# A change to a kernel

A Trainium2 kernel in Tile for eight cores. Each change is traced through the code before it is run; then its result is given, and at the end why.

## The inputs

From the reference program:

~~~python
D_MODEL = 1024
BATCH = 1
SEQ = 1024
DEPTH = 2
N_A = DEPTH // 2
N_B = DEPTH - N_A
HEAD_DIM = 64
N_HEADS = D_MODEL // HEAD_DIM
N_META = 16
BLOCK = 128
PAD = BLOCK - N_META
D_DECAY_LORA = max(32, int(round(1.8 * D_MODEL ** 0.5 / 32)) * 32)
D_AAA_LORA = max(32, int(round(1.8 * D_MODEL ** 0.5 / 32)) * 32)
D_MV_LORA = max(32, int(round(1.3 * D_MODEL ** 0.5 / 32)) * 32)
D_GATE_LORA = max(32, int(round(0.6 * D_MODEL ** 0.8 / 32)) * 32)
D_FF = int(math.ceil(8 * D_MODEL / 3 / 256)) * 256
CONV_WIDTH = 3
GN_EPS = 64e-5
RMS_EPS = 1e-6
kernel_name = "yoco_rwkv7_stickbreaking_hybrid"
~~~

The reference program's inputs, by name, type and shape, before any split over the cores:

~~~text
x: bfloat16 [1, 1024, 1024]
meta_tokens: bfloat16 [16, 1024]
norm_mix_g: bfloat16 [2, 1024]
norm_ffn_g: bfloat16 [2, 1024]
ffn_up: bfloat16 [2, 1024, 5632]
ffn_conv_w: bfloat16 [2, 3, 5632]
ffn_conv_b: bfloat16 [2, 5632]
ffn_down: bfloat16 [2, 2816, 1024]
rw_mix: bfloat16 [1, 6, 1024]
rw_wr: bfloat16 [1, 1024, 1024]
rw_wk: bfloat16 [1, 1024, 1024]
rw_wv: bfloat16 [1, 1024, 1024]
rw_wo: bfloat16 [1, 1024, 1024]
rw_w0: bfloat16 [1, 1024]
rw_w1: bfloat16 [1, 1024, 64]
rw_w2: bfloat16 [1, 64, 1024]
rw_a0: bfloat16 [1, 1024]
rw_a1: bfloat16 [1, 1024, 64]
rw_a2: bfloat16 [1, 64, 1024]
rw_g1: bfloat16 [1, 1024, 160]
rw_g2: bfloat16 [1, 160, 1024]
rw_kk: bfloat16 [1, 1024]
rw_ka: bfloat16 [1, 1024]
rw_rk: bfloat16 [1, 16, 64]
rw_lnx_g: bfloat16 [1, 1024]
rw_lnx_b: bfloat16 [1, 1024]
rw_v0: bfloat16 [0, 1024]
rw_v1: bfloat16 [0, 1024, 32]
rw_v2: bfloat16 [0, 32, 1024]
kv_norm_g: bfloat16 [1024]
sb_wk: bfloat16 [1024, 1024]
sb_wv: bfloat16 [1024, 1024]
sb_wq: bfloat16 [1, 1024, 1024]
sb_wo: bfloat16 [1, 1024, 1024]
final_norm_g: bfloat16 [1024]
~~~

## The kernel

This version passes the check below. Parts that the changes do not touch are left out, as marked.

~~~python
from contextlib import ExitStack
import numpy as np
import concourse.bass as bass
from concourse import mybir
from concourse.kernels.custom_comms.mesh import tile_mesh_alltoall_device, tile_mesh_allgather_device
AF = mybir.ActivationFunctionType
OP = mybir.AluOpType
BF = mybir.dt.bfloat16
HF = mybir.dt.float16
F32 = mybir.dt.float32
G8 = [list(range(8))]
L, D, NM, T, NC_ = 1040, 1024, 16, 130, 8
E0 = T + 4
E1 = T + 2
FF, F2 = 2816, 5632
C = 64
NCH = 17
LP = NCH * C
NPAIR = 9
LN2 = float(np.log(2.0))
GN_EPS, RMS_EPS = 64e-5, 1e-6
def input_shard_spec():
    ax = ("core_a", "core_b", "hbm")
    return {
        "rw_kk": (None, ax),
        "rw_ka": (None, ax),
        "rw_rk": (None, ax, None),
        "rw_lnx_g": (None, ax),
        "rw_lnx_b": (None, ax),
    }
# ... lines 31 to 33 left out
    same = (p // 64) == (c // 64)
# ... lines 35 to 38 left out
    bones = same.astype(np.float32)
# ... lines 40 to 50 left out
def kernel(tc, ins, outs):
    nc = tc.nc
    V, A, P, PE = nc.vector, nc.scalar, nc.gpsimd, nc.tensor
# ... lines 54 to 56 left out
    def evac(out, in_):
        flip[0] ^= 1
        if flip[0]:
            A.copy(out, in_)
        else:
            V.tensor_copy(out, in_)
# ... lines 63 to 65 left out
    wpool = tc.sbuf_pool(name="wpool", bufs=12)
    with cpool as cp, wpool as wp:
        def slab_rows(w2d, k0, n=4, gate=None, gate_fn=None):
            t = wp.tile([128, 4, 1024], BF, name="slab", tag="slab")
            if gate is not None:
                (gate_fn or P.tensor_copy)(t[0:1, 0, 0:1], gate)
            nc.sync.dma_start(out=t[:, 0:n, :], in_=w2d[k0 * 128:(k0 + n) * 128, :].rearrange("(k p) n -> p k n", p=128))
            return t
        def slab_cols(w2d, c0):
            t = wp.tile([128, 8, 512], BF, name="slabc", tag="slab")
            nc.sync.dma_start(out=t[:], in_=w2d[:, c0:c0 + 512].rearrange("(k p) n -> p k n", p=128))
            return t
        def two(w2d, gate=None, gate_fn=None):
            return [slab_rows(w2d, 0, gate=gate, gate_fn=gate_fn), slab_rows(w2d, 4)]
        def ksl(slabs, kt, m):
            return slabs[kt // 4][:, kt % 4, m * 128:(m + 1) * 128]
        cst = cp.tile([128, cnp.shape[1]], HF, name="cst")
        A.dma_start(out=cst[:, 0:128], in_=cdram[:, 0:128])
        A.preload_act_table_set("natural_log_exp_and_others")
        def cc(name):
            o, n = coff[name]
            return cst[:, o:o + n]
        ident = cc("ident")
        identb = cp.tile([128, 128], BF, name="identb")
        V.tensor_copy(identb[:], ident)
        ones = cp.tile([128, 128], BF, name="ones")
        V.memset(ones[:], 1.0)
        mb = cp.tile([128, E0], BF, name="mb")
        V.memset(mb[:], 1.0)
        V.memset(mb[:, 0:2], 0.0)
        epsr = cp.tile([128, 1], F32, name="epsr")
        V.memset(epsr[:], RMS_EPS)
        epsg = cp.tile([128, 1], F32, name="epsg")
        V.memset(epsg[:], GN_EPS)
        bkk = cp.tile([128, 1], F32, name="bkk")
        V.memset(bkk[:], 10.0 * LN2)
        H = cp.tile([128, 8, E0], F32, name="H")
        VT = cp.tile([128, 112], F32, name="VT")
        CV = [cp.tile([128, 4, 44], F32, name=f"CV{i}") for i in range(2)]
        YG = cp.tile([128, 4 + LP], HF, name="YG")
# ... lines 106 to 108 left out
        rcv = {}
        for nme in "kvrg":
            rcv[nme] = rp.tile([128, LP], HF, name=f"r_{nme}")
            P.memset(rcv[nme][:, L:LP], 0.0)
        rwa = rp.tile([128, 2, LP], HF, name="r_wa")
# ... lines 114 to 116 left out
        AR = p1.tile([128, 2, LP], BF, name="AR")
        ARc = AR[:].rearrange("p a (c s) -> p a c s", s=C)
        PP = p1.tile([128, NCH, C + 1], F32, name="PP")
        aF = p1.tile([128, NCH, C], HF, name="aF")
        bt = p1.tile([128, NCH, C], BF, name="bt")
        kt = p1.tile([128, NCH, C], BF, name="kt")
        bh = p1.tile([128, NCH, C], HF, name="bh")
        kh = p1.tile([128, NCH, C], HF, name="kh")
        bvb = p1.tile([128, LP], HF, name="bvb")
        SS = p1.tile([128, NCH + 1, C], HF, name="SS")
        SBD = p1.tile([128, NCH, 128], HF, name="SBD")
        GT = p1.tile([128, NCH, 128], HF, name="GT")
# ... lines 129 to 132 left out
        pieces = [(0, 512), (512, 512), (1024, 64)]
        ET = mybir.EngineType
        with tc.sbuf_pool(name="p0", bufs=1) as sp, tc.psum_pool(name="q0", bufs=8) as pp, tc.manual_schedule(engines={ET.PE, ET.Activation, ET.DVE, ET.SP}):
            def bank(dt=F32):
                return pp.tile([128, 512 if dt is F32 else 1024], dt, name="bk", tag="bk")
            xa = sp.tile([128, 1024], BF, name="xa")
            xm = sp.tile([22, 1024], BF, name="xm")
            offx = nc.s_assert_within(pid * T - 20 * s1, 0, 890, skip_runtime_bounds_check_because="core 0 starts at 0, core 7 at 890")
            xin = ins["x"][0]
            vA = sp.tile([64, 128], BF, name="vA")
            vB = sp.tile([37, 128], BF, name="vB")
# ... lines 144 to 148 left out
            w1t = sp.tile([128, 8, 64], BF, name="w1t")
            a1t = sp.tile([128, 8, 64], BF, name="a1t")
            g1t = sp.tile([128, 8, 160], BF, name="g1t")
            w2t = sp.tile([65, 1024], BF, name="w2t")
            a2t = sp.tile([65, 1024], BF, name="a2t")
            g2a = sp.tile([128, 1024], BF, name="g2a")
            g2b = sp.tile([32, 1024], BF, name="g2b")
# ... lines 156 to 166 left out
            def vec(nm, r0, n):
                nc.sync.dma_start(out=vB[r0:r0 + n, :], in_=ins[nm][:].flatten().rearrange("(r p) -> r p", p=128))
# ... lines 169 to 171 left out
            for nm, r0, n in (("norm_ffn_g", 0, 16), ("kv_norm_g", 16, 8), ("final_norm_g", 24, 8)):
                vec(nm, r0, n)
            wv.append(slab_rows(ins["rw_wv"][0], 4))
            nc.sync.dma_start(out=g2a[:], in_=ins["rw_g2"][0, 0:128, :])
            nc.sync.dma_start(out=g2b[:], in_=ins["rw_g2"][0, 128:160, :])
            cvr = sp.tile([88, 2, 2, 128], BF, name="cvr")
            for l in range(2):
                nc.sync.dma_start(out=cvr[:, l, 0, :], in_=ins["ffn_conv_w"][l, 0:2, :].flatten().rearrange("(r p) -> r p", p=128))
                nc.sync.dma_start(out=cvr[0:44, l, 1, :], in_=ins["ffn_conv_w"][l, 2, :].rearrange("(r p) -> r p", p=128))
                nc.sync.dma_start(out=cvr[44:88, l, 1, :], in_=ins["ffn_conv_b"][l, :].rearrange("(r p) -> r p", p=128))
            P.memset(kh[:], 1.0)
            P.memset(kh[:, :, 0:1], 0.0)
# ... lines 184 to 189 left out
            vt = sp.tile([128, 64], F32, name="vt")
            vtb = sp.tile([128, 64], BF, name="vtb")
# ... lines 192 to 194 left out
            sq = sp.tile([128, 1024], BF, name="sq")
            ss = sp.tile([128, 2], F32, name="ss")
            V.memset(ss[:], 1.0)
            A.activation(sq[:], xa[:], AF.Square, accum_out=ss[:, 0:1])
            nm_ = sp.tile([22, 1024], HF, name="nm_")
            V.scalar_tensor_tensor(nm_[:], xm[:], 1.0, xm[:], OP.mult, OP.mult, accum_out=ss[0:22, 1:2])
            rs = sp.tile([128, 2], F32, name="rs")
            A.activation(rs[:], ss[:], AF.Ln, scale=1.0 / D, bias=epsr[:])
            A.activation(rs[:], rs[:], AF.Exp, scale=-0.5)
            na = sp.tile([128, 1024], HF, name="na")
            V.tensor_scalar(na[:], xa[:], rs[:, 0:1], None, OP.mult)
            V.tensor_scalar(nm_[:], xm[:], rs[0:22, 1:2], None, OP.mult)
            def vb(i, n, k=8):
                return vtb[:, i:i + k].unsqueeze(2).to_broadcast([128, k, n])
            xpn = sp.tile([128, 8, 154], HF, name="xpn")
            V.memset(xpn[:, :, 0:4], 0.0)
            b2 = bank(HF)
            for k in range(8):
                PE.transpose(b2[:, k * 22:(k + 1) * 22], nm_[:, k * 128:(k + 1) * 128], ident[0:22, 0:22])
            for q in range(2):
                b = bank(HF)
                for k in range(4 * q, 4 * q + 4):
                    PE.transpose(b[:, (k % 4) * 128:(k % 4 + 1) * 128], na[:, k * 128:(k + 1) * 128], ident)
                if q == 0:
                    V.tensor_tensor(xpn[:, 0:4, 20:148], b[:, 0:512].rearrange("p (k t) -> p k t", k=4), vb(0, 128, 4), OP.mult)
                else:
                    for k in range(4, 8):
                        A.activation(xpn[:, k, 20:148], b[:, (k % 4) * 128:(k % 4 + 1) * 128], AF.Copy, scale=vt[:, k:k + 1])
            b2v = b2[:, 0:176].rearrange("p (k t) -> p k t", k=8)
            V.tensor_tensor(xpn[:, :, 148:154], b2v[:, :, 0:6], vb(0, 6), OP.mult)
            V.tensor_tensor(xpn[:, :, 4:20], b2v[:, :, 6:22], vb(0, 16), OP.mult)
            off = 20 * s1
            ng = sp.tile([128, 8, T], HF, name="ng")
            dx = sp.tile([128, 8, T], HF, name="dx")
            V.tensor_copy(ng[:], xpn[:, :, bass.ds(off + 4, T)])
            V.tensor_tensor(dx[:], xpn[:, :, bass.ds(off + 3, T)], ng[:], OP.subtract)
            def mix_tile():
                return sp.tile([128, 8, T], HF, name="mx", tag="mx", bufs=4)
            def mixed_v(i):
                m = mix_tile()
                for k in range(8):
                    V.scalar_tensor_tensor(m[:, k, :], dx[:, k, :], vt[:, 16 + 8 * i + k:17 + 8 * i + k], ng[:, k, :], OP.mult, OP.add)
                return m
            def mixed_a(i):
                m = mix_tile()
                for k in range(8):
                    A.activation(m[:, k, :], dx[:, k, :], AF.Copy, scale=vt[:, 16 + 8 * i + k:17 + 8 * i + k])
                V.tensor_tensor(m[:], m[:], ng[:], OP.add)
                return m
            def mixed_p(i):
                m = mix_tile()
                P.tensor_tensor(m[:], dx[:], vb(16 + 8 * i, T), OP.mult)
                P.tensor_tensor(m[:], m[:], ng[:], OP.add)
                return m
            sndt = [wp.tile([128, 4096], HF, name="slabh", tag="slab") for _ in range(2)]
            snd = {}
            swa = sndt[0][:, 0:16 * T].rearrange("p (a k t) -> p a k t", k=8, a=2)
            for i, nme in enumerate("krvg"):
                o = 16 * T if i == 0 else (i - 1) * 8 * T
                snd[nme] = sndt[1 if i else 0][:, o:o + 8 * T].rearrange("p (k t) -> p k t", k=8)
            def a2a(nme):
                tile_mesh_alltoall_device(tc, by8(rcv[nme]), snd[nme], replica_groups=G8)
            xg = mixed_p(5)
            xw = mixed_v(1)
            xaa = mixed_a(4)
            b = bank()
            for k in range(8):
                PE.matmul(b[0:64, 0:T], w1t[:, k, :], xw[:, k, :], start=(k == 0), stop=(k == 7))
            b2 = bank()
            for k in range(8):
                PE.matmul(b2[0:64, 0:T], a1t[:, k, :], xaa[:, k, :], start=(k == 0), stop=(k == 7))
            tw = sp.tile([65, T], HF, name="tw")
            ta = sp.tile([65, T], HF, name="ta")
            V.memset(tw[64:65, :], 1.0)
            V.memset(ta[64:65, :], 1.0)
            A.activation(tw[0:64, :], b[0:64, 0:T], AF.Tanh)
            A.copy(ta[0:64, :], b2[0:64, 0:T])
            xk = mixed_v(2)
            for ia, (nme, w2, tt, sc) in enumerate((("w", w2t, tw, -0.5 * float(np.exp(-0.5))), ("a", a2t, ta, -0.5))):
                tmp = sp.tile([128, 8, T], F32, name="tmp", bufs=2)
# ... lines 275 to 283 left out
            for k in range(8):
                PE.matmul(b[:, 0:T], g1t[:, k, 0:128], xg[:, k, :], start=(k == 0), stop=(k == 7))
            b2 = bank()
            for k in range(8):
                PE.matmul(b2[0:32, 0:T], g1t[:, k, 128:160], xg[:, k, :], start=(k == 0), stop=(k == 7))
            tg1 = sp.tile([128, T], HF, name="tg1")
            tg2 = sp.tile([32, T], HF, name="tg2")
            A.activation(tg1[:], b[:, 0:T], AF.Tanh, scale=0.5)
            A.activation(tg2[:], b2[0:32, 0:T], AF.Tanh, scale=0.5)
            A.preload_act_table_set("natural_log_exp_and_others")
            P.tensor_scalar(tg1[:], tg1[:], 0.5, 0.5, OP.mult, OP.add)
# ... lines 295 to 297 left out
            def proj(dst, slabs, src, g0=0, g1=3):
                for g in range(g0, g1):
                    m0, n = 3 * g, min(3, 8 - 3 * g)
                    b = bank()
                    for j in range(n):
                        for k in range(8):
                            PE.matmul(b[:, j * T:(j + 1) * T], ksl(slabs, k, m0 + j), src[:, k, :], start=(k == 0), stop=(k == 7))
                    evac(dst[:, m0:m0 + n, :], b[:, 0:n * T].rearrange("p (m t) -> p m t", m=n))
            proj(snd["k"], wk, xk)
            a2a("k")
            xpr = sp.tile([128, 8, 154], BF, name="xpr")
            P.memset(xpr[:, :, 0:4], 0.0)
            b = bank(BF)
            for k in range(8):
                PE.transpose(b[:, k * 128:(k + 1) * 128], xa[:, k * 128:(k + 1) * 128], identb[:])
            b2 = bank(BF)
            for k in range(8):
                PE.transpose(b2[:, k * 22:(k + 1) * 22], xm[:, k * 128:(k + 1) * 128], identb[0:22, 0:22])
            A.copy(xpr[:, :, 20:148], b[:].rearrange("p (k t) -> p k t", k=8))
            b2v = b2[:, 0:176].rearrange("p (k t) -> p k t", k=8)
            A.copy(xpr[:, :, 148:154], b2v[:, :, 0:6])
            A.copy(xpr[:, :, 4:20], b2v[:, :, 6:22])
            P.tensor_copy(H[:], xpr[:, :, bass.ds(off, E0)])
            b = bank(BF)
# ... lines 322 to 324 left out
            cum = wp.tile([128, 2048], F32, name="slabf", tag="slab")[:, 0:LP]
            Pinv = wp.tile([128, 2048], F32, name="slabf", tag="slab")[:, 0:LP].rearrange("p (c s) -> p c s", s=C)
            rn = wp.tile([128, 2048], F32, name="slabf", tag="slab")[:, 0:LP]
            hb = wp.tile([128, 4096], HF, name="slabh", tag="slab")
# ... lines 329 to 335 left out
            kam = sp.tile([128, 2], F32, name="kam")
# ... lines 337 to 342 left out
            k2 = sp.tile([128, NCH, C], HF, name="k2")
            V.memset(fl(k2)[:, L:LP], 0.0)
            V.tensor_tensor(by8(fl(k2)), by8(rcv["k"]), by8(fl(t1)), OP.mult)
            ksq = bt
            A.activation(fl(ksq), rcv["k"][:], AF.Square, scale=kkv)
            V.tensor_tensor(Ph, Pinv, PP[:, :, C:C + 1].to_broadcast([128, NCH, C]), OP.mult)
            proj(snd["v"], wv, xv, 0, 1)
            for o, n in pieces:
                b = bank()
                PE.matmul(b[:, 0:n], cc("bones"), fl(ksq)[:, o:o + n], start=True, stop=True)
                V.tensor_scalar(rn[:, o:o + n], b[:, 0:n], 1e-24, float(2.0 ** 20), OP.max, OP.mult)
            A.activation(rn, rn, AF.Ln)
# ... lines 355 to 358 left out
            a2a("v")
            V.scalar_tensor_tensor(kkn.rearrange("p c s -> p (c s)"), rcv["k"][:], kkv, rn, OP.mult, OP.mult)
            V.tensor_tensor(by8(nbf), by8(kknf), by8(rwa[:, 1, :]), OP.mult)
            V.tensor_tensor(aF[:], kkn, PP[:, :, 0:C], OP.mult)
            V.tensor_tensor(bt[:], nb, Pinv, OP.mult)
            A.copy(ARc[:, 0], aF[:])
            P.tensor_tensor(bh[:], nb, Ph, OP.mult)
            for g in range(3):
                m0, n = 3 * g, min(3, 8 - 3 * g)
                b = bank()
                for j in range(n):
                    PE.matmul(b[:, j * T:(j + 1) * T], g2a[:, (m0 + j) * 128:(m0 + j + 1) * 128], tg1[:], start=True, stop=False)
                    PE.matmul(b[:, j * T:(j + 1) * T], g2b[:, (m0 + j) * 128:(m0 + j + 1) * 128], tg2[:], start=False, stop=True)
                A.copy(snd["g"][:, m0:m0 + n, :], b[:, 0:n * T].rearrange("p (m t) -> p m t", m=n))
            a2a("g")
            V.tensor_tensor(ARc[:, 1], rv["r"], PP[:, :, 1:C + 1], OP.mult)
            for l in range(2):
                b = bank(BF)
                PE.transpose(b[:, 0:88], cvr[:, l, 0, :], identb[0:88, 0:88])
                PE.transpose(b[:, 88:176], cvr[:, l, 1, :], identb[0:88, 0:88])
                A.copy(CV[l][:], b[:, 0:176].rearrange("p (a m) -> p a m", a=4))
            P.tensor_tensor(ch(bvb), rv["r"], k2[:], OP.mult)
            brk = p1.tile([128, 128], HF, name="brk")
            V.tensor_scalar(brk[:], cc("bones"), rkv, None, OP.mult)
            mones = p1.tile([128, 128], HF, name="mones")
            V.tensor_scalar(mones[:], cc("bones"), 1.0 / 64, None, OP.mult)
            wo0 = two(ins["rw_wo"][0], rcv["g"][0:1, 0:1], A.copy)
        with ExitStack():
            np_ = [128] * 8 + [64]
            flat = lambda t: t[:].rearrange("p c s -> p (c s)")
            btf, ktf, bhf, khf, aFf = flat(bt), flat(kt), flat(bh), flat(kh), flat(aF)
            with tc.sbuf_pool(name="p1b", bufs=5) as st, tc.psum_pool(name="q1b", bufs=8) as pp:
                def b1(dt=F32):
                    return pp.tile([128, 512 if dt is F32 else 1024], dt, name="b1", tag="b1")
                def b2(i=None):
                    return [pp.tile([128, 512], F32, name="b2", tag="b1") for _ in range(2)]
                load = {"A": 0.0, "V": 0.0}
                def ev(out, in_, cols):
                    ca, cv = load["A"] + cols * 0.83 + 190, load["V"] + cols * 1.04 + 130
                    if ca <= cv:
                        load["A"] = ca
                        A.copy(out, in_)
                    else:
                        load["V"] = cv
                        V.tensor_copy(out, in_)
                def scan_chunk(c, TM, UW):
                    par = c % 2
                    rs_ = slice(64 * par, 64 * par + 64)
                    if c < NCH - 1:
                        b = b1()
                        for h in range(2):
                            hs = slice(64 * h, 64 * h + 64)
                            PE.matmul(b[hs, 0:64], TM[rs_, 2, hs], UW[rs_, h, 0:64], start=True, stop=False, skip_group_check=True)
                            PE.matmul(b[hs, 0:64], TM[rs_, 3, hs], TM[rs_, 0, hs], start=False, stop=False, skip_group_check=True)
                        PE.matmul(b[:, 0:64], GT[:, c, :], SS[:, c, :], start=False, stop=True, skip_group_check=True)
                        V.scalar_tensor_tensor(SS[:, c + 1, :], SS[:, c, :], PP[:, c, C:C + 1], b[:, 0:64], OP.mult, OP.add)
                        load["V"] += 200
                    P.tensor_copy(SBD[0:64, c, 0:64], SS[0:64, c, :])
                    P.tensor_copy(SBD[64:128, c, 64:128], SS[64:128, c, :])
                def finish(g, y):
                    o, n = pieces[g]
                    mu = b1()
                    PE.matmul(mu[:, 0:n], mones[:], y[:, 0:n], start=True, stop=True)
                    V.tensor_tensor(y[:, 0:n], y[:, 0:n], mu[:, 0:n], OP.subtract)
                    y2 = st.tile([128, 512], BF, name="y2", bufs=1)
                    A.activation(y2[:, 0:n], y[:, 0:n], AF.Square)
                    yield
                    bb = b1()
                    PE.matmul(bb[:, 0:n], brk[:], bvb[:, o:o + n], start=True, stop=True)
                    bo = st.tile([128, 512], HF, name="bo", bufs=1)
                    V.tensor_tensor(bo[:, 0:n], bb[:, 0:n], rcv["v"][:, o:o + n], OP.mult)
                    va = b1()
                    PE.matmul(va[:, 0:n], mones[:], y2[:, 0:n], start=True, stop=True)
                    rs2 = st.tile([128, 512], F32, name="rs2", bufs=1)
                    A.activation(rs2[:, 0:n], va[:, 0:n], AF.Ln, bias=epsg[:])
                    rs3 = st.tile([128, 512], HF, name="rs3", bufs=1)
                    A.activation(rs3[:, 0:n], rs2[:, 0:n], AF.Exp, scale=-0.5)
                    yield
                    V.scalar_tensor_tensor(y[:, 0:n], y[:, 0:n], lgv, rs3[:, 0:n], OP.mult, OP.mult)
                    V.scalar_tensor_tensor(y[:, 0:n], bo[:, 0:n], lbv, y[:, 0:n], OP.add, OP.add)
                    P.tensor_tensor(YG[:, 4 + o:4 + o + n], y[:, 0:n], rcv["g"][:, o:o + n], OP.mult)
                ys = [None] * 3
                def pair(p):
                    n = np_[p]
                    t0 = 128 * p
                    nch = n // 64
                    idn = ident[0:n, 0:n]
                    MK = st.tile([128, 2, 512], HF, name="MK", bufs=7)
                    MA = st.tile([128, 2, 128], HF, name="MA", bufs=4)
                    b = b2()
                    bA = b1()
                    for h in range(2):
                        hs = slice(64 * h, 64 * h + 64)
                        ar = AR[hs, :, t0:t0 + n]
                        bv = b[h][0:n, :].rearrange("p (a t) -> p a t", a=4)
                        PE.matmul(bv[:, 0:2, 0:n], btf[hs, t0:t0 + n], ar, start=True, stop=True)
                        PE.matmul(bv[:, 2:4, 0:n], ktf[hs, t0:t0 + n], ar, start=True, stop=True)
                    mk4 = MK[:].rearrange("p h (a t) -> p h a t", a=4)
                    mskv = cc("mask")[:, 0:512].rearrange("p (a t) -> p a t", a=4)
                    for h in range(2):
                        V.tensor_tensor(mk4[0:n, h, :, 0:n], b[h][0:n, :].rearrange("p (a t) -> p a t", a=4)[:, :, 0:n], mskv[0:n, :, 0:n], OP.mult)
                    bAs = [bA, b1()]
                    for h in range(2):
                        hs = slice(64 * h, 64 * h + 64)
                        PE.matmul(bAs[h][0:n, 0:n], AR[hs, 0, t0:t0 + n], btf[hs, t0:t0 + n], start=True, stop=True)
                        V.tensor_tensor(MA[0:n, h, 0:n], bAs[h][0:n, 0:n], cc("mask")[0:n, 512:512 + n], OP.mult)
                    load["V"] += 1800
                    mk = [[MK[0:n, h, o:o + n] for o in range(0, 512, 128)] + [MA[0:n, h, 0:n]] for h in range(2)]
                    yield
                    TM = st.tile([128, 4, 128], HF, name="TM", bufs=7)
                    b = b1(HF)
                    for i, src in enumerate((rcv["v"][:, t0:t0 + n], aFf[:, t0:t0 + n], bhf[:, t0:t0 + n], khf[:, t0:t0 + n])):
                        PE.transpose(b[0:n, i * 128:(i + 1) * 128], src, ident)
                    ev(TM[0:n], b[0:n, 0:512].rearrange("p (a c) -> p a c", a=4), 512)
                    full = n == 128
                    def npev(b, lo, hi):
                        t = st.tile([128, 2, 320], HF, name="NP", bufs=10)
                        if full:
                            for h in range(2):
                                ev(t[:, h, lo:hi], b[h][:, lo:hi], hi - lo)
                        else:
                            for h in range(2):
                                for o in range(lo, 256, 128):
                                    ev(t[0:n, h, o:o + n], b[h][0:n, o:o + n], n)
                                ev(t[0:n, h, 256:320], b[h][0:n, 256:320], 64)
                        return t
                    b = b2()
                    for h in range(2):
                        PE.matmul(b[h][0:n, 0:n], mk[h][0], mk[h][4], start=True, stop=True)
                        PE.matmul(b[h][0:n, 128:128 + n], mk[h][4], mk[h][0], start=True, stop=True)
                        PE.matmul(b[h][0:n, 256:320], idn, cc("i64")[0:n, :], start=True, stop=False)
                        for o in range(0, n, 64):
                            PE.matmul(b[h][0:n, 256:320], idn, mk[h][0][:, o:o + 64], start=False, stop=(o + 64 == n))
                    cur = npev(b, 0, 320)
                    yield
                    for it in range(1, 5):
                        b = b2()
                        last = it == 4
                        for h in range(2):
                            Pm, PT, TT = cur[0:n, h, 0:n], cur[0:n, h, 128:128 + n], cur[0:n, h, 256:320]
                            o = 128 if last else 0
                            PE.matmul(b[h][0:n, o:o + n], PT, Pm, start=True, stop=True)
                            if full and not last:
                                PE.matmul(b[h][:, 128:320], Pm, cur[:, h, 128:320], start=True, stop=False, skip_group_check=True)
                            else:
                                if not last:
                                    PE.matmul(b[h][0:n, 128:128 + n], Pm, PT, start=True, stop=True)
                                PE.matmul(b[h][0:n, 256:320], Pm, TT, start=True, stop=False, skip_group_check=True)
                            PE.matmul(b[h][0:n, 256:320], idn, TT, start=False, stop=True, skip_group_check=True)
                        cur = npev(b, 128 if last else 0, 320)
                        yield
                    b = b2()
                    TF = st.tile([128, 2, 128], HF, name="TF", bufs=4)
                    Xv = st.tile([128, 2, 64], HF, name="Xv", bufs=4)
                    UW = st.tile([128, 2, 128], HF, name="UW", bufs=7)
                    for h in range(2):
                        Pm, TT = cur[0:n, h, 128:128 + n], cur[0:n, h, 256:320]
                        PE.matmul(b[h][0:n, 0:64], Pm, TT, start=True, stop=False)
                        PE.matmul(b[h][0:n, 0:64], idn, TT, start=False, stop=True)
                        PE.matmul(b[h][0:n, 128:192], mk[h][2], TM[0:n, 0, 64 * h:64 * h + 64], start=True, stop=True)
                    for h in range(2):
                        V.tensor_tensor(TF[0:n, h, 0:n].rearrange("p (a t) -> p a t", t=64), b[h][0:n, 0:64].unsqueeze(1).to_broadcast([n, n // 64, 64]), cc("bones")[0:n, 0:n].rearrange("p (a t) -> p a t", t=64), OP.mult)
                    load["V"] += 500
                    for h in range(2):
                        ev(Xv[0:n, h, :], b[h][0:n, 128:192], 64)
                    yield
                    b = b1()
                    for h in range(2):
                        o = h * 128
                        PE.matmul(b[0:n, o:o + 64], TF[0:n, h, 0:n], Xv[0:n, h, :], start=True, stop=True)
                        PE.matmul(b[0:n, o + 64:o + 128], TF[0:n, h, 0:n], TM[0:n, 1, 64 * h:64 * h + 64], start=True, stop=True)
                    ev(UW[0:n, :, :], b[0:n, 0:256].rearrange("p (a t) -> p a t", a=2), 256)
                    yield
                    if 2 * p < NCH - 1:
                        b = b2()
                        for par in range(2):
                            rs_ = slice(64 * par, 64 * par + 64)
                            for h in range(2):
                                hs = slice(64 * h, 64 * h + 64)
                                PE.matmul(b[par][hs, 0:64], UW[rs_, h, 64:128], TM[rs_, 2, hs], start=True, stop=True)
                        for h in range(2):
                            hs = slice(64 * h, 64 * h + 64)
                            for par in range(2):
                                ev(GT[hs, 2 * p + par, hs], b[par][hs, 0:64], 64)
                    bq = b1()
                    for h in range(2):
                        hs = slice(64 * h, 64 * h + 64)
                        PE.matmul(bq[hs, 0:n], UW[0:n, h, 64:128], mk[h][1], start=True, stop=True)
                    Qt = st.tile([128, 128], HF, name="Qt", bufs=7)
                    V.tensor_tensor(Qt[:, 0:n], bq[:, 0:n], AR[:, 1, t0:t0 + n], OP.add)
                    load["V"] += 260
                    yield
                    for c in range(2 * p, 2 * p + nch):
                        scan_chunk(c, TM, UW)
                        yield
                    g = p // 4
                    if p % 4 == 0:
                        ys[g] = st.tile([128, 512], HF, name="ysb", bufs=3)
                    b = b1()
                    o = (p % 4) * 128
                    for h in range(2):
                        hs = slice(64 * h, 64 * h + 64)
                        PE.matmul(b[hs, 0:n], UW[0:n, h, 0:64], mk[h][1], start=True, stop=False, skip_group_check=True)
                        PE.matmul(b[hs, 0:n], TM[0:n, 0, hs], mk[h][3], start=False, stop=False, skip_group_check=True)
                    for j in range(nch):
                        PE.matmul(b[:, 64 * j:64 * j + 64], SBD[:, 2 * p + j, :], Qt[:, 64 * j:64 * j + 64], start=False, stop=(j == nch - 1), skip_group_check=True)
                    ev(ys[g][:, o:o + n], b[:, 0:n], n)
                    if p % 4 == 3 or p == NPAIR - 1:
                        yield
                        yield from finish(g, ys[g])
                live, nxt, tick = [], 0, 0
                while live or nxt < NPAIR:
                    if nxt < NPAIR and tick % 2 == 0:
                        live.append(pair(nxt))
                        nxt += 1
                    tick += 1
                    for gen in list(live):
                        try:
                            next(gen)
                        except StopIteration:
                            live.remove(gen)
        p1stack.close()
        rstack.close()
        def a2a_tokens(sp, src_ap, ne, name):
            snd = sp.tile([128, 8, ne], HF, name="snd" + name)
            V.tensor_copy(snd[:], src_ap)
            r = sp.tile([128, 8, ne], HF, name="rcv" + name)
            tile_mesh_alltoall_device(tc, r[:], snd[:], replica_groups=G8)
            return r
        def windows(buf, start, ne):
            a = buf[:, start:start + ne].unsqueeze(1).to_broadcast([128, 8, ne])
            return bass.AP(a.tensor, a.offset, [a.ap[0], [T, 8], [1, ne]])
        def add_proj(sp, bank, slabs, src, hv, ne):
            for g in range(3):
                m0, n = 3 * g, min(3, 8 - 3 * g)
                b = bank()
                for j in range(n):
                    for k in range(8):
                        PE.matmul(b[:, j * ne:(j + 1) * ne], ksl(slabs, k, m0 + j), src[:, k, :], start=(k == 0), stop=(k == 7))
                V.tensor_tensor(hv[:, m0:m0 + n, :], hv[:, m0:m0 + n, :], b[:, 0:n * ne].rearrange("p (m t) -> p m t", m=n), OP.add)
        def rstd(sp, bank, hv, ne):
            b = bank()
            sq = sp.tile([128, 8, E0], BF, name="sqn")
            for q in range(2):
                A.activation(sq[:, 4 * q:4 * q + 4, 0:ne], hv[:, 4 * q:4 * q + 4, :], AF.Square)
                for k in range(4 * q, 4 * q + 4):
                    PE.matmul(b[:, 0:ne], ones[:], sq[:, k, 0:ne], start=(k == 0), stop=(k == 7))
            r = sp.tile([128, E0], F32, name="rstd")
            A.activation(r[:, 0:ne], b[:, 0:ne], AF.Ln, scale=1.0 / D, bias=epsr[:])
            A.activation(r[:, 0:ne], r[:, 0:ne], AF.Exp, scale=-0.5)
            return r
        def normed(out, hv, r, gi, ne):
            for k in range(8):
                V.scalar_tensor_tensor(out[:, k, :], hv[:, k, :], VT[:, gi + k:gi + k + 1], r[:, 0:ne], OP.mult, OP.mult)
        def ffn(lay, hv, ne, mask):
            no = ne - 2
            up, dn = ins["ffn_up"][lay], ins["ffn_down"][lay]
            cb = {}
            for i in (0, 5, 6, 1, 7, 2, 8, 3, 9, 4, 10):
                cb[i] = slab_cols(up, 512 * i)
            dsl = [slab_rows(dn, 4 * i, min(4, 22 - 4 * i)) for i in range(6)]
            with tc.sbuf_pool(name="ff", bufs=1) as sp, tc.psum_pool(name="fq", bufs=5) as pp:
                def bank():
                    return pp.tile([128, 512], F32, name="bk", tag="bk")
# ... lines 623 to 625 left out
                hn = sp.tile([128, 8, ne], HF, name="hn")
                normed(hn, hv, r, 16 + 8 * lay, ne)
                act = sp.tile([128, 22, no], HF, name="act")
                acc = [pp.tile([128, 512], F32, name=f"acc{i}", bufs=1) for i in range(3)]
                w = CV[lay]
                def conv(m):
                    b = bank()
                    for k in range(8):
                        PE.matmul(b[:, 0:ne], cb[m // 4][:, k, (m % 4) * 128:(m % 4) * 128 + 128], hn[:, k, :], start=(k == 0), stop=(k == 7))
                    t = sp.tile([128, no], F32, name="cv", bufs=6)
                    A.activation(t[:], b[:, 2:ne], AF.Identity, scale=w[:, 2, m:m + 1], bias=w[:, 3, m:m + 1])
                    V.scalar_tensor_tensor(t[:], b[:, 1:ne - 1], w[:, 1, m:m + 1], t[:], OP.mult, OP.add)
                    V.scalar_tensor_tensor(t[:], b[:, 0:no], w[:, 0, m:m + 1], t[:], OP.mult, OP.add)
                    return t
                for i in range(22):
                    tg = conv(i)
                    tv = conv(22 + i)
                    sg = sp.tile([128, no], F32, name="sg", bufs=4)
                    A.activation(sg[:], tg[:], AF.Silu)
                    V.tensor_tensor(act[:, i, :], sg[:], tv[:], OP.mult)
                    for m in range(8):
                        PE.matmul(acc[m // 3][:, (m % 3) * no:(m % 3) * no + no], dsl[i // 4][:, i % 4, m * 128:(m + 1) * 128], act[:, i, :], start=(i == 0 and m % 3 == 0), stop=(i == 21), skip_group_check=True)
                ho = hv[:, :, 2:ne]
                for g in range(3):
# ... lines 650 to 652 left out
        with tc.sbuf_pool(name="w0", bufs=1) as sp, tc.psum_pool(name="w0q", bufs=4) as pp:
            bank = lambda: pp.tile([128, 512], F32, name="bk", tag="bk")
            yr = a2a_tokens(sp, windows(YG, 0, E0), E0, "y")
            add_proj(sp, bank, wo0, yr, H, E0)
        h2 = ffn(0, H, E0, None)
        wsb = {"k": two(ins["sb_wk"]), "v": two(ins["sb_wv"]), "q": two(ins["sb_wq"][0])}
        rstack = ExitStack()
        rp = rstack.enter_context(tc.sbuf_pool(name="rcv1", bufs=1))
        rcv = {n: rp.tile([128, L], HF, name=f"r1_{n}") for n in "kvq"}
        with tc.sbuf_pool(name="qk", bufs=1) as sp, tc.psum_pool(name="qkp", bufs=4) as pp:
            bank = lambda: pp.tile([128, 512], F32, name="bk", tag="bk")
            ho = h2[:, :, 2:E1]
            r = rstd(sp, bank, ho, T)
            xkv = sp.tile([128, 8, T], HF, name="xkv")
            xq = sp.tile([128, 8, T], HF, name="xq")
            normed(xkv, ho, r, 32, T)
            normed(xq, ho, r, 8, T)
            for nme, src in (("k", xkv), ("q", xq), ("v", xkv)):
                dst = sp.tile([128, 8, T], HF, name="s1" + nme)
                for g in range(3):
# ... lines 673 to 678 left out
                    if nme == "q":
                        A.mul(dst[:, m0:m0 + n, :], bv, 0.125)
                    else:
                        evac(dst[:, m0:m0 + n, :], bv)
                tile_mesh_alltoall_device(tc, rcv[nme][:].rearrange("p (r t) -> p r t", r=8), dst[:], replica_groups=G8)
        wo1 = two(ins["sb_wo"][0], rcv["v"][0:1, 0:1])
        groups = [(0, 384), (384, 384), (768, 272)]
        OG = rp.tile([128, 2 + L], HF, name="OG")
        V.memset(OG[:, 0:2], 0.0)
        with tc.sbuf_pool(name="at", bufs=1) as sp, tc.psum_pool(name="atq", bufs=3) as pp:
            vtok = sp.tile([128, 9, 128], HF, name="vtok")
            for g in range(2):
                ks = range(8 * g, min(9, 8 * g + 8))
                b = pp.tile([128, 1024], HF, name="O", bufs=2)
                for k in ks:
                    n = min(128, L - 128 * k)
                    PE.transpose(b[0:n, (k % 8) * 128:(k % 8) * 128 + 128], rcv["v"][:, 128 * k:128 * k + n], ident)
                n = 128 if g == 0 else 16
                V.tensor_copy(vtok[0:n, ks[0]:ks[-1] + 1, :], b[0:n, 0:128 * len(ks)].rearrange("p (k c) -> p k c", c=128))
            am2 = cc("am").unsqueeze(1).to_broadcast([128, 2, 128])
            units = {}
            for q0, qn in groups:
                for kb in range((q0 + qn - 1) // 128, -1, -1):
# ... lines 702 to 706 left out
                    z = pp.tile([128, 2, 512], F32, name="z2")
                    for h in range(2):
                        hs = slice(64 * h, 64 * h + 64)
                        PE.matmul(z[0:kn, h, 0:n], rcv["k"][hs, 128 * kb:128 * kb + kn], rcv["q"][hs, qs:qs + n], start=True, stop=True)
                    s32 = sp.tile([128, 2, 384], F32, name="s32", bufs=3)
                    A.activation(s32[0:kn, :, 0:n], z[0:kn, :, 0:n], AF.Softplus)
                    ls = sp.tile([128, 2, n], HF, name=f"ls{q0}_{kb}")
                    sb_ = sp.tile([128, 2, n], HF, name=f"sb{q0}_{kb}")
                    V.tensor_tensor(ls[0:kn], z[0:kn, :, 0:n], s32[0:kn, :, 0:n], OP.subtract)
                    if diag:
                        P.tensor_tensor(sb_[0:kn, :, 0:dn_], s32[0:kn, :, 0:dn_], am2[0:kn, :, 0:dn_], OP.mult)
                        if n > dn_:
                            P.tensor_copy(sb_[0:kn, :, dn_:n], s32[0:kn, :, dn_:n])
                    else:
                        P.tensor_copy(sb_[0:kn], s32[0:kn, :, 0:n])
                    units[q0, kb] = (kn, qs, n, diag, dn_, ls, sb_)
            state = []
            for q0, qn in groups:
                state.append(dict(q0=q0, qn=qn, kbs=list(range((q0 + qn - 1) // 128, -1, -1)), first=True))
            def step(sd):
                q0, qn = sd["q0"], sd["qn"]
                if sd["first"]:
                    sd["D"] = pp.tile([128, 2, 512], F32, name="z2")
                    sd["O"] = pp.tile([128, 512], F32, name="O", bufs=2)
                kb = sd["kbs"].pop(0)
                kn, qs, n, diag, dn_, ls, sb_ = units[q0, kb]
                Dt, O = sd["D"], sd["O"]
                c0 = qs - q0
                for h in range(2):
                    PE.matmul(Dt[:, h, c0:qn], cc("nst")[0:kn, :], sb_[0:kn, h, :], start=sd["first"], stop=True, skip_group_check=True)
                e = sp.tile([128, 2, 384], F32, name="e", bufs=3)
                V.tensor_tensor(e[0:kn, :, 0:n], Dt[0:kn, :, c0:qn], ls[0:kn], OP.add)
                if kb > 0:
                    for h in range(2):
                        PE.matmul(Dt[:, h, c0:qn], cc("nstc")[0:kn, :], sb_[0:kn, h, :], start=False, stop=True, skip_group_check=True)
                wt = sp.tile([128, 2, 384], HF, name="wt", bufs=3)
                A.activation(wt[0:kn, :, 0:n], e[0:kn, :, 0:n], AF.Exp)
                if diag:
                    P.tensor_tensor(wt[0:kn, :, 0:dn_], wt[0:kn, :, 0:dn_], am2[0:kn, :, 0:dn_], OP.mult)
                for h in range(2):
                    hs = slice(64 * h, 64 * h + 64)
                    PE.matmul(O[hs, c0:qn], vtok[0:kn, kb, hs], wt[0:kn, h, 0:n], start=sd["first"], stop=True, skip_group_check=True)
                sd["first"] = False
                if not sd["kbs"]:
                    evac(OG[:, 2 + q0:2 + q0 + qn], O[:, 0:qn])
                    return False
                return True
            live = [state[2], state[1]]
            rest = [state[0]]
            while live:
                nl = []
                for sd in live:
                    if step(sd):
                        nl.append(sd)
                    elif rest:
                        nl.append(rest.pop(0))
                live = nl
        with tc.sbuf_pool(name="w1", bufs=1) as sp, tc.psum_pool(name="w1q", bufs=4) as pp:
            bank = lambda: pp.tile([128, 512], F32, name="bk", tag="bk")
# ... lines 766 to 768 left out
        mb1 = cp.tile([128, E1], BF, name="mb1")
        V.tensor_copy(mb1[:], mb[:, bass.ds(2 * s1, E1)])
        h4 = ffn(1, h2, E1, mb1[:])
        with tc.sbuf_pool(name="fin", bufs=1) as sp, tc.psum_pool(name="finq", bufs=4) as pp:
            bank = lambda dt=F32: pp.tile([128, 512 if dt is F32 else 1024], dt, name="bk", tag="bk")
            r = rstd(sp, bank, h4, T)
            fn = sp.tile([128, 8, T], BF, name="fn")
            normed(fn, h4, r, 40, T)
            om = sp.tile([128, 1024], BF, name="om")
            o2 = sp.tile([2, 1024], BF, name="o2")
            b, b2 = bank(BF), bank(BF)
            for k in range(8):
                PE.transpose(b[:, k * 128:(k + 1) * 128], fn[:, k, 0:128], identb[:])
                PE.transpose(b2[0:2, k * 128:(k + 1) * 128], fn[:, k, 128:130], identb[:])
            V.tensor_copy(om[:], b[:])
            A.copy(o2[:], b2[0:2, :])
            ga = sp.tile([128, 8, 1024], BF, name="ga")
            g2_ = sp.tile([2, 8, 1024], BF, name="g2_")
# ... lines 787 to 790 left out
            for r_ in range(1, 8):
                (nc.sync if r_ % 2 else A).dma_start(out=out[130 * r_ - 16:130 * r_ + 112, :], in_=ga[:, r_, :])
            for r_ in range(8):
                (nc.sync if r_ % 2 else A).dma_start(out=out[130 * r_ + 112:130 * r_ + 114, :], in_=g2_[:, r_, :])
~~~

## The check

Each version is built for the chip and then run in the instruction-level simulator with its race detector on. The run must end, and the outputs must be finite and agree with the reference within bounds. A version can fail by a data race, a semaphore race, a deadlock, NaN or inf, wrong values, a read of memory that it has not written, or a refusal by the build. The simulator fills memory that was never written with NaN and refuses most reads of bytes that still belong to an earlier tile. Tile gives a tile its slot at its first write; tiles of one tag take their slots in the order in which the code first writes them, while other ready work may be reordered; a deadlock over slots is found when the kernel is built. The race detector takes semaphore waits and drains, with what follows from them, as order. Queue order serves between TensorE's matmuls and transposes, except in the row-tile case below; on another engine it does not order a compute instruction's write after an earlier compute instruction's read, whatever the distance. It also counts as data races, when nothing orders them, two engines on one PSUM bank and 32-partition quadrant, reads included; two matmuls from different row tiles of one tiling mode into one bank and quadrant; and two Pool instructions in which different Q7 cores both read or both write the same 16 partitions, the cores being counted from each operand's start partition. A wait on an engine's compute instruction covers its earlier compute instructions. Most reads of SBUF or PSUM bytes last written under another tensor's name are refused, padding included.

## Change 1, to the kernel above

~~~diff
--- before.py
+++ after.py
@@ -382,7 +382,7 @@
             V.tensor_scalar(brk[:], cc("bones"), rkv, None, OP.mult)
             mones = p1.tile([128, 128], HF, name="mones")
             V.tensor_scalar(mones[:], cc("bones"), 1.0 / 64, None, OP.mult)
-            wo0 = two(ins["rw_wo"][0], rcv["g"][0:1, 0:1], A.copy)
+            wo0 = two(ins["rw_wo"][0], rcv["v"][0:1, 0:1], A.copy)
         with ExitStack():
             np_ = [128] * 8 + [64]
             flat = lambda t: t[:].rearrange("p c s -> p (c s)")
@@ -416,7 +416,7 @@
                     P.tensor_copy(SBD[0:64, c, 0:64], SS[0:64, c, :])
                     P.tensor_copy(SBD[64:128, c, 64:128], SS[64:128, c, :])
                 def finish(g, y):
-                    o, n = pieces[g]
+                    o, n = ((0, 512), (512, 384), (896, 192))[g]
                     mu = b1()
                     PE.matmul(mu[:, 0:n], mones[:], y[:, 0:n], start=True, stop=True)
                     V.tensor_tensor(y[:, 0:n], y[:, 0:n], mu[:, 0:n], OP.subtract)
@@ -443,7 +443,7 @@
                     t0 = 128 * p
                     nch = n // 64
                     idn = ident[0:n, 0:n]
-                    MK = st.tile([128, 2, 512], HF, name="MK", bufs=7)
+                    MK = st.tile([128, 2, 512], HF, name="MK", bufs=8)
                     MA = st.tile([128, 2, 128], HF, name="MA", bufs=4)
                     b = b2()
                     bA = b1()
@@ -465,14 +465,14 @@
                     load["V"] += 1800
                     mk = [[MK[0:n, h, o:o + n] for o in range(0, 512, 128)] + [MA[0:n, h, 0:n]] for h in range(2)]
                     yield
-                    TM = st.tile([128, 4, 128], HF, name="TM", bufs=7)
+                    TM = st.tile([128, 4, 128], HF, name="TM", bufs=8)
                     b = b1(HF)
                     for i, src in enumerate((rcv["v"][:, t0:t0 + n], aFf[:, t0:t0 + n], bhf[:, t0:t0 + n], khf[:, t0:t0 + n])):
                         PE.transpose(b[0:n, i * 128:(i + 1) * 128], src, ident)
                     ev(TM[0:n], b[0:n, 0:512].rearrange("p (a c) -> p a c", a=4), 512)
                     full = n == 128
                     def npev(b, lo, hi):
-                        t = st.tile([128, 2, 320], HF, name="NP", bufs=10)
+                        t = st.tile([128, 2, 320], HF, name="NP", bufs=9)
                         if full:
                             for h in range(2):
                                 ev(t[:, h, lo:hi], b[h][:, lo:hi], hi - lo)
@@ -507,20 +507,19 @@
                             PE.matmul(b[h][0:n, 256:320], idn, TT, start=False, stop=True, skip_group_check=True)
                         cur = npev(b, 128 if last else 0, 320)
                         yield
-                    b = b2()
+                    b = b1()
                     TF = st.tile([128, 2, 128], HF, name="TF", bufs=4)
                     Xv = st.tile([128, 2, 64], HF, name="Xv", bufs=4)
-                    UW = st.tile([128, 2, 128], HF, name="UW", bufs=7)
+                    UW = st.tile([128, 2, 128], HF, name="UW", bufs=8)
                     for h in range(2):
                         Pm, TT = cur[0:n, h, 128:128 + n], cur[0:n, h, 256:320]
-                        PE.matmul(b[h][0:n, 0:64], Pm, TT, start=True, stop=False)
-                        PE.matmul(b[h][0:n, 0:64], idn, TT, start=False, stop=True)
-                        PE.matmul(b[h][0:n, 128:192], mk[h][2], TM[0:n, 0, 64 * h:64 * h + 64], start=True, stop=True)
-                    for h in range(2):
-                        V.tensor_tensor(TF[0:n, h, 0:n].rearrange("p (a t) -> p a t", t=64), b[h][0:n, 0:64].unsqueeze(1).to_broadcast([n, n // 64, 64]), cc("bones")[0:n, 0:n].rearrange("p (a t) -> p a t", t=64), OP.mult)
-                    load["V"] += 500
-                    for h in range(2):
-                        ev(Xv[0:n, h, :], b[h][0:n, 128:192], 64)
+                        PE.matmul(b[0:n, 64 * h:64 * h + 64], Pm, TT, start=True, stop=False)
+                        PE.matmul(b[0:n, 64 * h:64 * h + 64], idn, TT, start=False, stop=True)
+                        PE.matmul(b[0:n, 128 + 64 * h:192 + 64 * h], mk[h][2], TM[0:n, 0, 64 * h:64 * h + 64], start=True, stop=True)
+                    for h in range(2):
+                        V.tensor_tensor(TF[0:n, h, 0:n].rearrange("p (a t) -> p a t", t=64), b[0:n, 64 * h:64 * h + 64].unsqueeze(1).to_broadcast([n, n // 64, 64]), cc("bones")[0:n, 0:n].rearrange("p (a t) -> p a t", t=64), OP.mult)
+                    load["V"] += 400
+                    ev(Xv[0:n].rearrange("p h t -> p (h t)"), b[0:n, 128:256], 128)
                     yield
                     b = b1()
                     for h in range(2):
@@ -544,18 +543,20 @@
                     for h in range(2):
                         hs = slice(64 * h, 64 * h + 64)
                         PE.matmul(bq[hs, 0:n], UW[0:n, h, 64:128], mk[h][1], start=True, stop=True)
-                    Qt = st.tile([128, 128], HF, name="Qt", bufs=7)
+                    Qt = st.tile([128, 128], HF, name="Qt", bufs=8)
                     V.tensor_tensor(Qt[:, 0:n], bq[:, 0:n], AR[:, 1, t0:t0 + n], OP.add)
                     load["V"] += 260
                     yield
+                    ready[p] = post(p, n, nch, TM, UW, Qt, mk)
+                def post(p, n, nch, TM, UW, Qt, mk):
                     for c in range(2 * p, 2 * p + nch):
                         scan_chunk(c, TM, UW)
                         yield
-                    g = p // 4
-                    if p % 4 == 0:
+                    g = 0 if p < 4 else 1 if p < 7 else 2
+                    if p in (0, 4, 7):
                         ys[g] = st.tile([128, 512], HF, name="ysb", bufs=3)
                     b = b1()
-                    o = (p % 4) * 128
+                    o = (p - (0, 4, 7)[g]) * 128
                     for h in range(2):
                         hs = slice(64 * h, 64 * h + 64)
                         PE.matmul(b[hs, 0:n], UW[0:n, h, 0:64], mk[h][1], start=True, stop=False, skip_group_check=True)
@@ -563,20 +564,25 @@
                     for j in range(nch):
                         PE.matmul(b[:, 64 * j:64 * j + 64], SBD[:, 2 * p + j, :], Qt[:, 64 * j:64 * j + 64], start=False, stop=(j == nch - 1), skip_group_check=True)
                     ev(ys[g][:, o:o + n], b[:, 0:n], n)
-                    if p % 4 == 3 or p == NPAIR - 1:
+                    if p in (3, 6, 8):
                         yield
                         yield from finish(g, ys[g])
-                live, nxt, tick = [], 0, 0
-                while live or nxt < NPAIR:
-                    if nxt < NPAIR and tick % 2 == 0:
-                        live.append(pair(nxt))
-                        nxt += 1
+                ready = {}
+                order = [0, 1, 2, 8, 3, 4, 5, 6, 7]
+                live, tick, done, tail = [], 0, 0, []
+                while live or order or done < NPAIR or tail:
+                    if order and tick % 2 == 0:
+                        live.append(pair(order.pop(0)))
                     tick += 1
                     for gen in list(live):
-                        try:
-                            next(gen)
-                        except StopIteration:
+                        if next(gen, "end") == "end":
                             live.remove(gen)
+                    if done in ready and len(tail) < 3:
+                        tail.append(ready.pop(done))
+                        done += 1
+                    for gen in list(tail):
+                        if next(gen, "end") == "end":
+                            tail.remove(gen)
         p1stack.close()
         rstack.close()
         def a2a_tokens(sp, src_ap, ne, name):
~~~

### Trace

1. Hunks in order.
 - Gate of `wo0`: source of the one-element `A.copy` moves from `rcv["g"]` to `rcv["v"]`.
 - `finish`: ranges become (0,512), (512,384), (896,192).
 - `MK`, `TM`, `UW`, `Qt`: 7 to 8 bufs. `NP`: 10 to 9.
 - TF step: one `b1()` bank instead of two, columns 0:128 for T and 128:256 for Xv, with one evacuation.
 - `pair` ends after `Qt` and stores `ready[p] = post(...)`; `post` holds scan, y and finish, with groups starting at pairs 0, 4, 7.
 - Driver: fronts in order 0,1,2,8,3..7, plus a `tail` of at most three posts.

2. Gate. Does the weaker gate expose a slab? `(gate_fn or P.tensor_copy)(t[0:1, 0, 0:1], gate)` is only a first write to the slab; the slot itself comes from the release of an earlier slab tile, and Tile orders the following DMA behind the copy, a write after a write on one tile. The second slab, `slab_rows(w2d, 4)`, was never gated. `rcv["v"]` is filled under its own name by `a2a("v")`, before this line in the code. ScalarE reads SBUF fp16 and writes bf16 SBUF, which is legal. The gate sets timing, not which bytes are free.

3. Ranges. Pairs 0-3 give columns 0:512 of the first `ysb`; pairs 4-6 use o = 0, 128, 256 and fill 384; pair 7 uses o = 0 and n = 128, pair 8 o = 128 and n = 64, filling 192. 512+384+192 = 1088 = `LP`. The last `YG` write is columns 900:1092, the tile's width `4 + LP`. Every `n` is at most 512 fp32, one bank. Each finish reads exactly what its group wrote, if the order holds (step 5).

4. Front timing by hand. Yields per front: mask 1, TM/NP 2, four iterations to 6, TF 7, UW 8, Qt 9; the tenth `next` sets `ready` and returns "end". Starts are ticks 0,2,4,6(pair 8),8,10,12,14,16(pair 7). Ready ticks: pair 0 at 9, 1 at 11, 2 at 13, 8 at 15, 3 at 17, 4 at 19, 5 at 21, 6 at 23, 7 at 25. `done` takes posts in number order, one per tick: 9, 11, 13, 17, 19, 21, 23, 25, and post 8 at 26 with tail [6, 7], length 2 below 3. A plain `yield` returns None, so no early "end". The loop ends after `tail` empties.

5. Is the state chain in order? Post p does chunk 2p on its first tick and 2p+1 on the second. The tightest place is tick 26: tail is [6, 7, 8], so post 7 emits chunk 15, writing `SS[:, 16, :]`, before post 8 copies `SS[0:64, 16, :]` to `SBD`. At tick 27 post 7 allocates `ys[2]` and writes columns 0:128, then post 8 writes 128:192 into it. At tick 28 finish 2 starts. The list order closes it. GT of chunks 2p and 2p+1 is written at the ninth `next` of front p, before `ready[p]`; chunk 16 has no update, and `if 2 * p < NCH - 1` is false for pair 8.

6. Finish overlap with the one-buffer tags. Post 6: y at 25, `y2` at 26, `bo`/`rs2`/`rs3` at 27, last reads at 28. Post 8: `y2` at 28, `bo` and the rest at 29. `y2` of group 1 was last read at 27; `rs3` and `bo` were last read at 28 by post 6, ahead of tick 29. Group 0 ends at tick 22. Every release precedes the next tile's write in code order, so no slot cycle here.

7. Long-lived tiles. Pair 8's MK, TM, UW and Qt stay until tick 27. Nine tiles per tag in 8 slots: only the ninth, pair 7, reuses one. Its MK is first written at tick 16, TM at 17, UW at 23, Qt at 24; pair 0's last reads are at tick 11. A slot is therefore released by earlier code, whether slots rotate or come from a free pool. No deadlock here.

8. NP at 9. A front starting at s writes NP at s+1..s+5 and last reads at s+6. Odd ticks write three tiles, even ticks two. Nine tiles back is over three ticks back, while a tile's last read is one tick after its write. At most six are needed together (three old, three new). MA, TF and Xv, four bufs each, are read one step later and written every two ticks. Closed.

9. The merged bank. Could a start flag spoil an open group? The order is: T of head 0, `start=True` at 0:64, then the identity matmul adding there; Xv of head 0, start at 128:192; T of head 1 at 64:128 with its add; Xv of head 1 at 192:256. The Trainium skill's PSUM page says a first matmul clears written-bits across the bank and quadrants but keeps data. Each accumulating group ends before the next start, so only finished columns lose bits. All operands start at partition 0 with K = n, so there is one row tile. The columns do not overlap.

10. Readers of that bank: two VectorE multiplies, then `ev(Xv[0:n].rearrange("p h t -> p (h t)"), b[0:n, 128:256], 128)` on ScalarE or VectorE. Two engines on one bank would collide, but this is one tile, and Tile serializes same-bank accesses by two engines within a tensor. `Xv` is contiguous [2, 64], and columns 128+64h match head h. One PSUM input per VectorE instruction; `bones` is SBUF. Legal.

11. Other PSUM. Each `b1` tile is written and evacuated within one generator step, none across a yield; the largest step uses four of 8 banks. More interleaving only queues behind evacuations in earlier code.

12. Names. `post` receives p, n, nch, TM, UW, Qt, mk; `t0`, `idn`, `full` are not used there. `ready` is assigned before any generator runs. Pair 8's tiles are read only in rows 0:64, the rows it writes. Pool's `SBD` copies and `YG` writes touch different tensors, so the reordering adds no shared bytes.

13. Space. Growth: MK 2048, TM 1024, UW 512, Qt 256, less NP 1280, net 2560 bytes. p1b: 16384+2048+8192+11520+2048+1024+4096+2048+5120 (y2, bo, rs2, rs3)+3072 = 55552. wpool 12×8192 = 98304. Printed p1 tiles about 33376, rcv 13056, cp 9536 plus `cst` (at least 1344 columns by the names printed, 2688 bytes). Total about 212512 against about 212,800. The margin is some 300 bytes. `_consts` and part of the allocations are left out, so the total cannot be fixed; what is printed fits, but not comfortably.

14. Weighing. No ordering, slot, bank or index fault follows from the printed lines. The riskiest new access is post 8's use of `SS[:, 16, :]` and `ys[2]` in the same ticks as post 7, closed by `for gen in list(tail)` running post 7 first. The remaining doubt is the tight SBUF total, where the printed sum fits. The forecast is a pass.

Verdict before the run: it passes the check (chance of passing: 85 in 100).

### Result

The version passed the check.

## Why change 1 passed

A near version deadlocked:

~~~text
concourse.bass_interp.DeadlockException: Deadlock detected!
Tile MK_1254 (needed by I-1263, InstTensorTensor from kernel.py::459) is waiting for a slot of tag 'MK' (without tag= or offset=, a tile's tag is its name) of pool 'p1b' (bufs=7); all of that tag's slots are held by MK_1054, MK_1151, MK_754, MK_792, MK_841, MK_901, MK_972.
Tile TM_1350 (needed by I-1356, InstTensorCopy from kernel.py::403) is waiting for a slot of tag 'TM' (without tag= or offset=, a tile's tag is its name) of pool 'p1b' (bufs=7); all of that tag's slots are held by TM_1032, TM_1129, TM_1232, TM_770, TM_819, TM_879, TM_950.
[cut]
~~~

From that version to this one (the hunks that bear on the fault; 4 others are left out):

~~~diff
--- before.py
+++ after.py
@@ -444,5 +444,5 @@
                     nch = n // 64
                     idn = ident[0:n, 0:n]
-                    MK = st.tile([128, 2, 512], HF, name="MK", bufs=7)
+                    MK = st.tile([128, 2, 512], HF, name="MK", bufs=8)
                     MA = st.tile([128, 2, 128], HF, name="MA", bufs=4)
                     b = b2()
@@ -466,5 +466,5 @@
                     mk = [[MK[0:n, h, o:o + n] for o in range(0, 512, 128)] + [MA[0:n, h, 0:n]] for h in range(2)]
                     yield
-                    TM = st.tile([128, 4, 128], HF, name="TM", bufs=7)
+                    TM = st.tile([128, 4, 128], HF, name="TM", bufs=8)
                     b = b1(HF)
                     for i, src in enumerate((rcv["v"][:, t0:t0 + n], aFf[:, t0:t0 + n], bhf[:, t0:t0 + n], khf[:, t0:t0 + n])):
@@ -545,16 +544,18 @@
                         hs = slice(64 * h, 64 * h + 64)
                         PE.matmul(bq[hs, 0:n], UW[0:n, h, 64:128], mk[h][1], start=True, stop=True)
-                    Qt = st.tile([128, 128], HF, name="Qt", bufs=7)
+                    Qt = st.tile([128, 128], HF, name="Qt", bufs=8)
                     V.tensor_tensor(Qt[:, 0:n], bq[:, 0:n], AR[:, 1, t0:t0 + n], OP.add)
                     load["V"] += 260
                     yield
+                    ready[p] = post(p, n, nch, TM, UW, Qt, mk)
+                def post(p, n, nch, TM, UW, Qt, mk):
                     for c in range(2 * p, 2 * p + nch):
                         scan_chunk(c, TM, UW)
                         yield
-                    g = p // 4
-                    if p % 4 == 0:
+                    g = 0 if p < 4 else 1 if p < 7 else 2
+                    if p in (0, 4, 7):
                         ys[g] = st.tile([128, 512], HF, name="ysb", bufs=3)
                     b = b1()
-                    o = (p % 4) * 128
+                    o = (p - (0, 4, 7)[g]) * 128
                     for h in range(2):
                         hs = slice(64 * h, 64 * h + 64)
@@ -564,18 +565,23 @@
                         PE.matmul(b[:, 64 * j:64 * j + 64], SBD[:, 2 * p + j, :], Qt[:, 64 * j:64 * j + 64], start=False, stop=(j == nch - 1), skip_group_check=True)
                     ev(ys[g][:, o:o + n], b[:, 0:n], n)
-                    if p % 4 == 3 or p == NPAIR - 1:
+                    if p in (3, 6, 8):
                         yield
                         yield from finish(g, ys[g])
-                live, nxt, tick = [], 0, 0
-                while live or nxt < NPAIR:
-                    if nxt < NPAIR and True:
-                        live.append(pair(nxt))
-                        nxt += 1
+                ready = {}
+                order = [0, 1, 2, 8, 3, 4, 5, 6, 7]
+                live, tick, done, tail = [], 0, 0, []
+                while live or order or done < NPAIR or tail:
+                    if order and tick % 2 == 0:
+                        live.append(pair(order.pop(0)))
                     tick += 1
                     for gen in list(live):
-                        try:
-                            next(gen)
-                        except StopIteration:
+                        if next(gen, "end") == "end":
                             live.remove(gen)
+                    if done in ready and len(tail) < 3:
+                        tail.append(ready.pop(done))
+                        done += 1
+                    for gen in list(tail):
+                        if next(gen, "end") == "end":
+                            tail.remove(gen)
         p1stack.close()
         rstack.close()
~~~

The most breakable place is slot reuse of the tiles a pair holds from its masks to its y matmuls: `MK`, `TM`, `UW`, `Qt`.

The near version starts a pair on every tick (`if nxt < NPAIR and True:`) with `bufs=7`. Pair 7 would first write `MK` at tick 7 and `TM` at tick 8. Pair 0 last reads both on its twelfth step, tick 11. The message shows this: seven holders and an eighth tile waiting, `MK_1254` and `TM_1350`. The rest of the cycle is cut off; likely the shared PSUM tag `b1` closes it.

Here `if order and tick % 2 == 0:` spaces the fronts. Only the ninth front, pair 7, reuses one of 8 slots. It writes `MK` at tick 16 and `TM` at 17, after pair 0's post ended at 11. The early pair 8 keeps its tiles until tick 27, which eight slots allow. The kernel before the change was protected by the same `tick % 2 == 0`: its eighth pair starts at tick 14.

The deciding rule, from the setting and the message, is that same-tag first writes follow code order and each needs a free slot. The near version gave no program, so nothing reached a chip. A pass in the simulator settles nothing about a chip.

The trace in hindsight. The forecast was right. Steps 4 and 7 decided it: the ready ticks and the reuse of slots only by pair 7 recount correctly.

Step 8 is false in "three old, three new": an odd tick has two old and three new, an even tick three old and two new, so five. Its "over three ticks back" is exactly three for the third tile of an odd tick and for the second tile of an even tick. Nine slots still suffice.

Step 12 is false in "read only in rows 0:64": `Qt[:, 64 * j:64 * j + 64]` is read on all 128 rows, which `Qt[:, 0:n]` wrote.

Step 13 rested on left-out lines (`_consts` and part of the allocations); the pass settles that the space suffices.

To carry over. When a change alters how often generator fronts start or parks one early, compare, for each tag held across steps, the tick at which each tile after the last free slot is first written with the earliest last read among the tiles that hold the slots.
